# A change to a kernel

A Trainium2 kernel in Tile. Each change is traced through the code before it is run; then its result is given, and at the end why.

## The inputs

From the reference program:

~~~python
D_MODEL = 1024
BATCH = 1
SEQ = 512
DEPTH = 1
CHUNK = 64
LEFT_CHUNKS = 8
BAND = LEFT_CHUNKS + 1
N_HEADS = 16
HEAD_DIM = 64
D_ATTN = N_HEADS * HEAD_DIM
MAX_REL = 128
D_RNN = D_MODEL
N_RG_BLOCKS = 16
RG_BLOCK = D_RNN // N_RG_BLOCKS
CONV_W = 4
RG_C = 8.0
D_FF = ((8 * D_MODEL // 3 + 255) // 256) * 256
IN_COLS = 3 * D_ATTN + 2 * D_RNN + 2 * D_MODEL
EPS = 1e-6
NEG_INF = -1e30
kernel_name = "hybrid_chunked_attn_rglru_gated_block"
_drawn_inputs = setup_inputs
def setup_inputs(seed: int = 0) -> dict:
    key = jax.random.key(seed)
    ks = jax.random.split(key, 20)
    L = DEPTH
    def nrm(k, shape, fan_in):
        return jax.random.normal(k, shape, jnp.float32) * (fan_in ** -0.5)
    x = jax.random.normal(ks[0], (BATCH, SEQ, D_MODEL), jnp.float32)
    norm_mix_g = 1.0 + 0.05 * jax.random.normal(ks[1], (L, D_MODEL), jnp.float32)
    w_in = nrm(ks[2], (L, D_MODEL, IN_COLS), D_MODEL)
    b_merge = 0.01 * jax.random.normal(ks[3], (L, 2 * D_MODEL), jnp.float32)
    rel_table = 0.5 * jax.random.normal(ks[4], (L, N_HEADS, 2 * MAX_REL + 1), jnp.float32)
    w_attn_out = nrm(ks[5], (L, D_ATTN, D_MODEL), D_ATTN)
    conv_w = nrm(ks[6], (L, CONV_W, D_RNN), CONV_W)
    conv_b = 0.01 * jax.random.normal(ks[7], (L, D_RNN), jnp.float32)
    w_rg_r = nrm(ks[8], (L, N_RG_BLOCKS, RG_BLOCK, RG_BLOCK), RG_BLOCK)
    b_rg_r = 0.01 * jax.random.normal(ks[9], (L, D_RNN), jnp.float32)
    w_rg_i = nrm(ks[10], (L, N_RG_BLOCKS, RG_BLOCK, RG_BLOCK), RG_BLOCK)
    b_rg_i = 0.01 * jax.random.normal(ks[11], (L, D_RNN), jnp.float32)
    u = jax.random.uniform(ks[12], (L, D_RNN), jnp.float32, 0.9, 0.999)
    a0 = u ** (1.0 / RG_C)
    rg_lambda = jnp.log(a0) - jnp.log1p(-a0)
    w_rnn_out = nrm(ks[13], (L, D_RNN, D_MODEL), D_RNN)
    w_o = nrm(ks[14], (L, D_MODEL, D_MODEL), D_MODEL)
    norm_ffn_g = 1.0 + 0.05 * jax.random.normal(ks[15], (L, D_MODEL), jnp.float32)
    w_ffn_in = nrm(ks[16], (L, D_MODEL, 2 * D_FF), D_MODEL)
    w_ffn_out = nrm(ks[17], (L, D_FF, D_MODEL), D_FF)
    final_norm_g = 1.0 + 0.05 * jax.random.normal(ks[18], (D_MODEL,), jnp.float32)
    return {"x": x, "norm_mix_g": norm_mix_g, "w_in": w_in, "b_merge": b_merge,
            "rel_table": rel_table, "w_attn_out": w_attn_out, "conv_w": conv_w,
            "conv_b": conv_b, "w_rg_r": w_rg_r, "b_rg_r": b_rg_r, "w_rg_i": w_rg_i,
            "b_rg_i": b_rg_i, "rg_lambda": rg_lambda, "w_rnn_out": w_rnn_out, "w_o": w_o,
            "norm_ffn_g": norm_ffn_g, "w_ffn_in": w_ffn_in, "w_ffn_out": w_ffn_out,
            "final_norm_g": final_norm_g}
def setup_inputs(seed=0):
    import zlib
    import numpy as np
    out = dict(_drawn_inputs(seed))
    spreads = {}
    factors = {'norm_mix_g': 2.9,
     'b_merge': 25.827,
     'conv_b': 3.199,
     'b_rg_r': 38.212,
     'b_rg_i': 34.542,
     'norm_ffn_g': 4.39}
    for name, (base, spread) in spreads.items():
        noise = np.random.default_rng([zlib.crc32(name.encode()), seed]).standard_normal(out[name].shape)
        drawn = base * np.exp(spread * noise) if base else spread * noise
        out[name] = __import__('jax').numpy.asarray(drawn.astype(out[name].dtype))
    for name, factor in factors.items():
        out[name] = (out[name] * factor).astype(out[name].dtype)
    return out
~~~

## The kernel

This version passes the check below. Parts that the changes do not touch are left out, as marked.

~~~python
from contextlib import ExitStack
import concourse.bass as bass
import concourse.tile as tile
from concourse import mybir
from concourse._compat import with_exitstack
from concourse.masks import make_identity
F32 = mybir.dt.float32
F32R = mybir.dt.float32r
AF = mybir.ActivationFunctionType
ALU = mybir.AluOpType
PSUM = bass.MemoryType.PSUM
P = 128
D = 1024
S = 512
# ... lines 15 to 18 left out
DFF = 2816
FT = DFF // P
# ... lines 21 to 28 left out
CW = 256
N_PLAIN = 2
# ... lines 31 to 36 left out
def block_kernel(ctx: ExitStack, tc: tile.TileContext, x, norm_mix_g, w_in, b_merge, rel_table,
                 w_attn_out, conv_w, conv_b, w_rg_r, b_rg_r, w_rg_i, b_rg_i, rg_lambda,
                 w_rnn_out, w_o, norm_ffn_g, w_ffn_in, w_ffn_out, final_norm_g, out):
# ... lines 40 to 64 left out
    def mm3(o, sh, sl, mh, ml, start, stop, parts=False):
        pe.matmul(o, sh, mh, start=start, stop=False, skip_group_check=parts)
        pe.matmul(o, sh, ml, start=False, stop=False, skip_group_check=parts)
        pe.matmul(o, sl, mh, start=False, stop=stop, skip_group_check=parts)
    def split(hi, lo, src):
        act.activation(hi, src, AF.Copy)
        dve.tensor_sub(lo, src, f(hi))
    def split_pair(o, src):
        split(o[:, 0], o[:, 1], src)
    def cols(src, col, width=CW):
        return (src, col, width)
    chunks = []
    index = {}
    def plan(name, *parts, rows=0, kts=KT):
        index[name] = len(chunks)
        chunks.append((name, parts, rows, kts))
    for j in range(0, KT, 2):
        plan(f"xr{j}", cols(w_in, C_XR + j * P))
        plan(f"gr{j}", cols(w_in, C_GR + j * P))
        if j < 4:
            plan(f"ga{j}", cols(w_in, C_GA + j * P))
        plan(f"gb{j}", cols(w_in, C_GB + j * P))
    def plan_qk(pr):
        plan(f"qk{pr}", cols(w_in, C_Q + pr * P, P), cols(w_in, C_K + pr * P, P))
    v_groups = ((0, 3), (1, 2))
    v_kinds = ("w11", "t1", "t2", "w22", "t3", "w21", "t4")
    plan_qk(0)
    plan_qk(1)
    for j in range(0, KT, 2):
        plan(f"yb{j}", cols(w_rnn_out, j * P))
    for kind in v_kinds:
        plan(f"v_{kind}")
    for pr in range(2, HEADS // 2):
        plan_qk(pr)
    for j in (4, 6):
        plan(f"ga{j}", cols(w_in, C_GA + j * P))
    for j in range(0, KT, 2):
        plan(f"ya{j}", cols(w_attn_out, j * P))
    o_kinds = ("w11", "w21", "t1", "t2", "w22", "t3", "t4")
    for kind in o_kinds:
        plan(f"o_{kind}")
    f_units = [f"f{w}{n}" for n in range(3) for w in "gu"]
    f_first = ("w11", "w21", "t4", "t1", "t2", "w22", "t3")
    for unit in f_units:
        for kind in f_first if unit == f_units[0] else v_kinds:
            plan(f"{unit}_{kind}")
    plain, paired = list(range(N_PLAIN)), list(range(N_PLAIN, FT // 2))
    def plan_out(cc, i):
        plan(f"fo{cc}_{i}", cols(w_ffn_out, cc * S, S), rows=2 * i * P, kts=2)
    def plan_block(kind, i):
        plan(f"{kind}_{i}", rows=2 * i * P)
    for i in range(FT // 2):
        plan_out(0, i)
    for i in plain[:-2]:
        plan_out(1, i)
    for i in paired:
        plan_block("t12", i)
    for kind in ("t3b", "t4"):
        for i in paired:
            plan_block(kind, i)
    for i in plain[-2:]:
        plan_out(1, i)
    made = []
    whole, every = slice(0, CW), slice(0, S)
    raws = {}
    extra = {}
    def load(name, k):
        _, parts, rows, kts = chunks[index[name]]
        wide = sum(width for *_, width in parts)
        n = min(4 * CW // wide, kts - k)
        at = rows + k * P
        raw = out_raw_home(name) if name[:2] == "fo" else wp.tile([P, n, wide], F32, tag="raw", bufs=3, name=f"raw_{name}_{k}")
        to = 0
        for src, col, width in parts:
            sp.dma_start(out=raw[:, :, to:to + width],
                         in_=src[at:at + n * P, col:col + width].rearrange("(k p) e -> p k e", p=P))
            to += width
        raws[name, k] = raw
    barrier = ["o_w11"]
    spare = [None]
    out_count = [0]
    out_room = [None]
    raw_count = [0]
    def out_raw_home(name):
        n = raw_count[0] = raw_count[0] + (out_room[0] is not None)
        pl, bufs = (out_room[0], 1) if n % 4 == 2 else (wp, 3)
        return pl.tile([P, 2, S], F32, tag="raw", bufs=bufs, name=f"raw_{name}")
    def out_home(name):
        n = out_count[0] = out_count[0] + 1
        pl, bufs = (wp, 4) if n % 7 in (1, 2, 3, 4) else (out_room[0], 3)
        return pl.tile([P, 2, 2, S], F32R, tag="whl", bufs=bufs, name=f"whl_{name}")
    lows = []
# ... lines 157 to 165 stand in the diff
    for g in groups:
        for kind in ("t1", "t2", "t3", "t4"):
            t = dr.tile([P, len(g), S], F32, name=f"out_{kind}_{g[0]}")
            for n, i in enumerate(g):
                out_t[kind, i] = t, n
    def out_t_at(kind, i):
        t, n = out_t[kind, i]
        return t[:, n]
    def out_rows(g, kh, half):
        rows = w_ffn_out[2 * g[0] * P:2 * (g[-1] + 1) * P, half * S:half * S + S]
        return rows.rearrange("(i k p) n -> k p i n", k=2, p=P)[kh]
    def out_copy(kind, g):
        tc.keep_in_program_order(sp.dma_start(out=out_t[kind, g[0]][0][:], in_=out_rows(g, *{"t1": (0, 1), "t2": (1, 1), "t3": (1, 1), "t4": (1, 0)}[kind])))
    def out_add(kind, g, after=None):
        if after is not None:
            cell = cp.tile([P, NT], F32, tag="lsum", bufs=2, name=f"cell_{kind}_{g[0]}")
            tc.keep_in_program_order(pool.tensor_copy(cell[:, 0:1], after))
        what = {"t1": lambda: out_rows(g, 0, 0), "t3": lambda: out_rows(g, 0, 1),
                "t2": lambda: out_t["t1", g[0]][0][:], "t4": lambda: out_t["t2", g[0]][0][:]}[kind]()
        tc.keep_in_program_order(pool.dma_start(out=out_t[kind, g[0]][0][:], in_=what, accum_op=ALU.add, max_dma_last_dim=4096))
    copies = [(out_copy, kind, g) for kinds in (("t1", "t3"), ("t2",), ("t4",)) for g in groups for kind in kinds]
    adds = [(out_add, kind, g) for kinds in (("t1", "t3"), ("t2",), ("t4",)) for g in groups for kind in kinds]
    def step(todo, n=1, **more):
        for _ in range(min(n, len(todo))):
            what, *of = todo.pop(0)
            what(*of, **more)
    def out_sums(name, rows):
        kind, i = name.split("_")
        i = int(i)
        if kind == "t4":
            hl = spare[0].tile([P, 2, S], F32R, tag="act", bufs=13, name=f"whl_{name}")
        else:
            hl = out_home(name)
        if kind == "t4":
            if i not in t4_raw:
                raw = out_raw_home(name)
                for n, i_ in enumerate(paired[i - paired[0]:][:2]):
                    sp.dma_start(out=raw[:, n], in_=out_t_at("t4", i_))
                    t4_raw[i_] = raw[:, n]
            raw = t4_raw[i]
        else:
            raw = out_raw_home(name)
        if kind == "t12":
            sp.dma_start(out=raw[:, 0], in_=out_t_at("t1", i))
            sp.dma_start(out=raw[:, 1], in_=out_t_at("t2", i))
        elif kind == "t3b":
            sp.dma_start(out=raw[:, 0], in_=out_t_at("t3", i))
            sp.dma_start(out=raw[:, 1], in_=w_ffn_out[rows + P:rows + 2 * P, S:])
        else:
# ... lines 215 to 220 stand in the diff
    v_t1, v_t2 = [], []
    def v_raw(kind, kh, half, u):
        raw = wp.tile([P, 2, S], F32, tag="raw", bufs=3, name=f"raw_v_{kind}_{kh}{half}{u}")
        at = kh * S + u * CW
        for n, gr in enumerate(v_groups[half]):
            sp.dma_start(out=raw[:, :, n * CW:(n + 1) * CW],
                         in_=w_in[at:at + CW, C_V + gr * CW:C_V + (gr + 1) * CW].rearrange("(k p) e -> p k e", p=P))
        return raw[:]
    def v_weight_sums(u):
        b11, b12, b22 = v_raw("t", 0, 0, u), v_raw("t", 0, 1, u), v_raw("t", 1, 1, u)
        t1, t2 = (aw.tile([P, 2, S], F32, tag="v", bufs=4, name=f"v_t{n}_{u}")[:] for n in (1, 2))
        dve.tensor_sub(t1, b12, b11)
        dve.tensor_sub(t2, b22, t1)
        v_t1.append(t1)
        v_t2.append(t2)
    def v_weights(kind):
        hl = [wp.tile([P, 2, 2, S], F32R, tag="whl", bufs=4, name=f"whl_v_{kind}_{u}") for u in range(2)]
        for u in range(2):
            if kind == "t1":
                src = v_t1[u]
            elif kind in ("t2", "t4"):
                src = v_t2[u]
            elif kind == "t3":
                src = v_raw(kind, 0, 0, u)
                tc.keep_in_program_order(dve.tensor_sub(src, v_t2[u], src))
            else:
                src = v_raw(kind, int(kind[1]) - 1, int(kind[2]) - 1, u)
                if kind == "w21":
                    dve.tensor_sub(v_t2[u], src, v_t2[u])
            split(hl[u][:, 0], hl[u][:, 1], src)
        return lambda part, k: hl[k // 2][:, part, k % 2]
    kept_sums = {(w, n): dr.tile([2, P, D], F32, name=f"{w}_t{n}") for w, n in (("o", 1), ("o", 2), ("f", 1), ("f", 2), ("f", 3))}
    kept_parts = {(w, n): dr.tile([2, P, 2 * D], F32, name=f"{w}_hl{n}") for w, n in (("o", 3), ("o", 4), ("f", 4))}
    def kept_block(dst, w, kh, half, u):
        at = kh * S + u * CW
        sp.dma_start(out=dst, in_={"o": w_o, "f": w_ffn_in}[w][at:at + CW, half * S:half * S + S].rearrange("(k p) e -> p k e", p=P))
    def sums_kept(pl, w, u):
        tiles = [pl.tile([P, 2, S], F32R, tag=f"b{n}", name=f"{w}_b{n}_{u}")[:] for n in range(4)]
        b11, b12, b21, b22 = (f(b) for b in tiles)
        for n, b in enumerate((b11, b12, b21, b22)):
            kept_block(b, w, n // 2, n % 2, u)
        tc.keep_in_program_order(dve.tensor_sub(b12, b12, b11))
        dve.tensor_sub(b22, b22, b12)
        dve.tensor_sub(b11, b22, b11)
        dve.tensor_sub(b21, b21, b22)
        for n, b in ((1, b12), (2, b22), (3, b11)):
            if (w, n) in kept_sums:
                sp.dma_start(out=kept_sums[w, n][u], in_=b.rearrange("p k e -> p (k e)"))
        for n, hi, lo in ((3, tiles[1], tiles[0]), (4, tiles[3], tiles[2])):
            if (w, n) not in kept_parts:
                continue
            act.activation(hi, f(lo), AF.Copy)
            dve.tensor_sub(lo, f(lo), f(hi))
            for part, o in enumerate((hi, lo)):
                sp.dma_start(out=kept_parts[w, n][u][:, part * D:(part + 1) * D], in_=f(o).rearrange("p k e -> p (k e)"))
    o_room = []
    def kept_weights(w, kind):
        if (w, kind) == ("f", "t4"):
            hl = [[sums_room.tile([P, 2, S], F32R, tag=f"t{1 + u}{part}", bufs=1, name=f"whl_f_t4_{u}{part}") for part in range(2)]
                  for u in range(2)]
            for u in range(2):
                for part in range(2):
                    ins = sp.dma_start(out=f(hl[u][part][:]).rearrange("p k e -> p (k e)"), in_=kept_parts[w, 4][u][:, part * D:(part + 1) * D])
                    if u == part == 0:
                        tc.keep_in_program_order(ins)
            return lambda part, k: hl[k // 2][part][:, k % 2]
        pl, bufs = (o_room[0], 2) if w == "o" and kind in ("w11", "t2", "t4") else (wp, 4)
        hl = [pl.tile([P, 2, 2, S], F32R, tag="whl", bufs=bufs, name=f"whl_{w}_{kind}_{u}") for u in range(2)]
        for u in range(2):
            if kind[0] == "t" and (w, int(kind[1])) in kept_parts:
                sp.dma_start(out=f(hl[u][:]).rearrange("p a k e -> p (a k e)"), in_=kept_parts[w, int(kind[1])][u])
                continue
            raw = wp.tile([P, 2, S], F32, tag="raw", bufs=3, name=f"raw_{w}_{kind}_{u}")
            if kind[0] == "w":
                kept_block(raw[:], w, int(kind[1]) - 1, int(kind[2]) - 1, u)
            else:
                sp.dma_start(out=raw[:].rearrange("p k e -> p (k e)"), in_=kept_sums[w, int(kind[1])][u])
            split(hl[u][:, 0], hl[u][:, 1], raw[:])
        return lambda part, k: hl[k // 2][:, part, k % 2]
    f_sums, f_loads, room = {}, [0], []
    def f_side(unit):
        return S if unit[2] != "2" else (DFF - 4 * S) // 2
    def f_raw(unit, kind, kh, side, u):
        wide = f_side(unit)
        f_loads[0] += 1
        pl, bufs = (room[0], 1) if f_loads[0] % 4 == 0 and room else (wp, 3)
        raw = pl.tile([P, 2, S], F32, tag="raw", bufs=bufs, name=f"raw_{unit}_{kind}_{kh}{side}{u}")
        at, col = kh * S + u * CW, "gu".index(unit[1]) * DFF + int(unit[2]) * 2 * S + side * wide
        sp.dma_start(out=raw[:, :, 0:wide], in_=w_ffn_in[at:at + CW, col:col + wide].rearrange("(k p) e -> p k e", p=P))
        return raw[:, :, 0:wide]
    def f_sum(unit, n, u, a, b):
        t = f_sums[n, u] = sums_room.tile([P, 2, S], F32, tag=f"t{n}{u}", bufs=1, name=f"t{n}_{unit}_{u}")[:, :, 0:f_side(unit)]
        return dve.tensor_sub(t, a, b)
    def f_weights(unit, kind):
        hl = [wp.tile([P, 2, 2, S], F32R, tag="whl", bufs=4, name=f"whl_{unit}_{kind}_{u}")[:, :, :, 0:f_side(unit)]
              for u in range(2)]
        srcs = []
        for u in range(2):
            if kind in ("t1", "t4"):
                src = f_sums[1 if kind == "t1" else 2, u]
            elif kind == "t2":
                tc.keep_in_program_order(f_sum(unit, 2, u, f_raw(unit, kind, 1, 1, u), f_sums[1, u]))
                src = f_sums[2, u]
            elif kind == "t3":
                src = f_raw(unit, kind, 0, 0, u)
                tc.keep_in_program_order(dve.tensor_sub(src, f_sums[2, u], src))
            else:
                src = f_raw(unit, kind, int(kind[1]) - 1, int(kind[2]) - 1, u)
            if kind == "w11":
                tc.keep_in_program_order(f_sum(unit, 1, u, f_raw(unit, kind, 0, 1, u), src))
            if kind == "w21":
                dve.tensor_sub(f_sums[2, u], src, f_sums[2, u])
            if kind in ("w11", "w21"):
                split(hl[u][:, 0], hl[u][:, 1], src)
            else:
                srcs.append(src)
        for u, src in enumerate(srcs):
            split(hl[u][:, 0], hl[u][:, 1], src)
        return lambda part, k: hl[k // 2][:, part, k % 2]
    def prefetch(n):
        while len(made) < min(n, len(chunks), index.get(barrier[0], len(chunks))):
            name, parts, rows, kts = chunks[len(made)]
            if name[:2] == "v_":
                made.append(v_weights(name[2:]))
                continue
            if name[:2] == "o_" or name[:3] == f_units[0]:
                made.append(kept_weights(name[0], name.split("_")[1]))
                continue
            if name[:3] in f_units:
                made.append(f_weights(*name.split("_")))
                continue
            if not parts:
                made.append(out_sums(name, rows))
                continue
            tiles = []
            wide = sum(width for *_, width in parts)
            step = 4 * CW // wide
            for k in range(0, kts, step):
                n_ = min(step, kts - k)
                if name in extra:
                    hl = extra[name].tile([P, 2, n_, wide], F32R, tag="whl", bufs=4, name=f"whl_{name}_{k}")
                elif name[:2] == "fo":
                    hl = out_home(name)
                else:
                    hl = wp.tile([P, 2, n_, wide], F32R, tag="whl", bufs=4, name=f"whl_{name}_{k}")
# ... lines 366 to 373 stand in the diff
        prefetch(index[name] + 1 + ahead)
        if index[name] + 1 == len(made):
            low_parts()
        return made[index[name]]
    def project(o, whl, c, xs, lo=0, hi=S):
        n = len(xs)
        for k in range(n):
            at = slice(c * P, (c + 1) * P)
            mm3(o[:, lo:hi], whl(0, k, at), whl(1, k, at),
                xs[k][:, 0, lo:hi], xs[k][:, 1, lo:hi], k == 0, k == n - 1)
    xt = [nm.tile([P, D], F32, name=f"x{t}") for t in range(NT)]
    for t in range(2):
        sp.dma_start(out=xt[t][:], in_=x[t * P:(t + 1) * P, :])
    idle = tg_.tile([P, S], mybir.dt.bfloat16, tag="tg", name="idle")
    dve.memset(idle[:], 0.0)
    busy = ps.tile([P, S], F32, tag="mm", bufs=4, name="busy")
    for _ in range(16):
        pe.matmul(busy[:], idle[:, 0:P], idle[:], start=True, stop=True)
    gm_r = nm.tile([8, P], F32, name="gm_r")
    act.dma_start(out=gm_r[:], in_=norm_mix_g.rearrange("(t p) -> t p", p=P))
    ident = cp.tile([P, P], F32, name="ident")
    make_identity(nc, ident[:])
    eps_t = cp.tile([P, 1], F32, name="eps_t")
    dve.memset(eps_t[:], EPS)
    warm = cp.tile([P, 1], F32, name="warm")
    act.activation(warm[:], eps_t[:], AF.Sqrt)
    load("xr0", 0)
    load("xr0", 4)
    for t in range(2, NT):
        sp.dma_start(out=xt[t][:], in_=x[t * P:(t + 1) * P, :])
    load("gr0", 0)
    wrg_raw = nm.tile([P, 8, 2, 64], F32, name="wrg_raw")
    for n, w in enumerate((w_rg_r, w_rg_i)):
        pairs = w.rearrange("(t two) d e -> two d t e", two=2)
        sp.dma_start(out=wrg_raw[0:64, :, n, :], in_=pairs[0])
        sp.dma_start(out=wrg_raw[64:128, :, 1 - n, :], in_=pairs[1])
    vr = nm.tile([NV, P], F32, name="vr")
    pool.dma_start(out=vr[V_CW:V_CW + 32, :], in_=conv_w.rearrange("w (t p) -> (w t) p", p=P))
    for at, vec, n in ((V_CB, conv_b, 8), (V_BR, b_rg_r, 8), (V_LAM, rg_lambda, 8), (V_BM, b_merge, 16),
                       (V_GF, norm_ffn_g, 8)):
        pool.dma_start(out=vr[at:at + n, :], in_=vec.rearrange("(t p) -> t p", p=P))
    for n in range(2):
        pool.dma_start(out=vr[V_BI:V_BI + 8, (1 - n) * 64:(1 - n) * 64 + 64],
                       in_=b_rg_i.rearrange("(t two p) -> two t p", two=2, p=64)[n])
    tab = nm.tile([HEADS, 2 * MAXREL + 1], F32, name="tab")
    act.dma_start(out=tab[:], in_=rel_table)
    def rstd(ssq, name):
        sd = cp.tile([P, 1], F32, tag="sd", bufs=4, name=f"sd_{name}")
        act.activation(sd[:], ssq, AF.Sqrt, bias=eps_t[:], scale=1.0 / D)
        rs = cp.tile([P, 1], F32, tag="rs", bufs=4, name=f"rs_{name}")
        dve.reciprocal(rs[:], sd[:])
        return rs
    def norm_half(pl, src, ssq, g, dst, half, name, whole_of, then=None, between=None, order=(0, 2, 4, 6), banks=None):
        xs = []
        for i in range(2):
            t = 2 * half + i
            rs = rstd(ssq[t], f"{name}{t}")
            xsc = pl.tile([P, D], F32, tag="xs", bufs=2, name=f"xs_{name}{t}")
            dve.tensor_scalar(xsc[:], src[t][:], rs[:, 0:1], None, ALU.mult)
            xs.append(xsc)
        if then:
            act.activation(warm[:], rs[:], then)
        for jp in order:
            if between:
                between(jp)
            pts = (banks(jp) if banks else
                   [ps.tile([P, 256], F32, tag=tag, bufs=2, name=f"pt_{name}{half}_{jp + j}") for j, tag in enumerate("ts")])
            pts = [pt[:, 0:256] for pt in pts]
            for i in range(2):
                for j in range(2):
                    pe.transpose(pts[j][:, i * P:(i + 1) * P], xs[i][:, (jp + j) * P:(jp + j + 1) * P], ident[:])
            parted = dst(jp, 0, half) is not None
            if parted:
                for j in range(2):
                    act.activation(dst(jp + j, 0, half), pts[j], AF.Identity, scale=g[:, jp + j:jp + j + 1])
                for j in range(2):
                    dve.scalar_tensor_tensor(dst(jp + j, 1, half), pts[j], g[:, jp + j:jp + j + 1],
                                             f(dst(jp + j, 0, half)), ALU.mult, ALU.subtract)
            for j in range(2):
                act.activation(whole_of(jp + j, half), pts[j], AF.Identity, scale=g[:, jp + j:jp + j + 1])
# ... lines 454 to 469 left out
    def softplus_neg():
# ... lines 471 to 474 left out
        act.activation(e[:], al[:], AF.Exp, scale=-1.0)
        e2 = cp.tile([P, 8], F32, name="sp_e2")
        dve.tensor_scalar(e2[:], e[:], 2.0, None, ALU.add)
# ... lines 478 to 484 left out
        pool.tensor_scalar(poly[:], s2[:], 1.0 / 17, 1.0 / 15, ALU.mult, ALU.add)
        for c in (13, 11, 9, 7, 5, 3):
            pool.tensor_mul(poly[:], poly[:], s2[:])
            pool.tensor_scalar(poly[:], poly[:], 1.0 / c, None, ALU.add)
        pool.tensor_mul(poly[:], poly[:], s2[:])
        pool.tensor_scalar(poly[:], poly[:], 1.0, None, ALU.add)
# ... lines 491 to 503 left out
    def rstds(half):
# ... lines 505 to 510 left out
        act.activation(sd[:, 0:1], q[:, 0:1], AF.Sqrt, bias=eps_t[:], scale=1.0 / D)
# ... lines 512 to 515 left out
        dve.tensor_tensor_reduce(junk[:, high], b[:, high], b[:, high], 1.0, 0.0, ALU.mult, ALU.add, q[:, 2:3])
        dve.tensor_scalar(q[:, 3:4], q[:, 2:3], 1.0 / D, EPS, ALU.mult, ALU.add)
        act.activation(sd[:, 1:2], q[:, 1:2], AF.Sqrt, bias=q[:, 3:4], scale=1.0 / D)
        return sd, rs
    def scaled_rows(half, i, xs, rs, at, eng=None):
        dst, src = xs[i][:, at], xt[2 * half + i][:, at]
        if eng is act:
            act.activation(dst, src, AF.Copy, scale=rs[:, i:i + 1])
# ... lines 524 to 535 left out
    def turned(half, xs, jp):
# ... lines 537 to 540 left out
        for j in range(2):
            act.activation(part_of(jp + j, 0, half), pts[j][:], AF.Identity, scale=gm[:, jp + j:jp + j + 1])
# ... lines 543 to 545 left out
    def part_of(k, part, half):
        return xnT[k][:, part, half * 256:half * 256 + 256]
    def chunk_in_parts(name):
        tiles = [wp.tile([P, 2, 4, CW], F32R, tag="whl", bufs=4, name=f"whl_{name}_{k}") for k in (0, 4)]
        def part(k, n, eng):
# ... lines 551 to 553 left out
            hi, lo, src = tiles[k // 4][:, 0, at], tiles[k // 4][:, 1, at], raws[name, k - k % 4][:, at]
            act.activation(hi, src, AF.Copy)
            eng.tensor_sub(lo, src, f(hi))
# ... lines 557 to 559 left out
        return part
# ... lines 561 to 572 left out
    def gate_weights():
        raw = wrg_raw[:].rearrange("p t a e -> p t (a e)")
        act.activation(wrg[:, 0], raw, AF.Copy)
        pool.tensor_sub(wrg[:, 1], raw, f(wrg[:, 0]))
# ... lines 577 to 614 left out
        src = ext_d[h:h + 1, 0:S]
# ... lines 616 to 623 left out
    def conv_in(j, po_xr):
        xc = rw.tile([P, S], F32, tag="xc", name=f"xc{j}")
        tap = vc[:, V_CW + 24 + j:V_CW + 25 + j]
        act.activation(xc[:], po_xr[:], AF.Identity, bias=vc[:, V_CB + j:V_CB + j + 1], scale=tap)
        return xc
    def conv_taps(j, po_xr, xc):
        for d in range(1, 4):
            at = V_CW + 8 * (3 - d) + j
            dve.scalar_tensor_tensor(xc[:, d:S], po_xr[:, 0:S - d], vc[:, at:at + 1], xc[:, d:S], ALU.mult, ALU.add)
    def conv_out(j, xc):
        xch = rw2.tile([P, 2, S], F32R, tag="xch", name=f"xch{j}")
        act.activation(xch[:, 0], xc[:], AF.Copy)
# ... lines 636 to 641 left out
    def gelu_in(j, po_gr):
        g = rw.tile([P, S], F32, tag="g", name=f"g{j}")
        act.activation(g[:], po_gr[:], AF.Square, scale=(GELU_C * GELU_A) ** 0.5)
        dve.scalar_tensor_tensor(g[:], g[:], GELU_C, po_gr[:], ALU.add, ALU.mult)
        return g
    def gelu_out(g, po_gr):
        act.activation(g[:], g[:], AF.Tanh)
        dve.scalar_tensor_tensor(g[:], g[:], 1.0, po_gr[:], ALU.add, ALU.mult)
# ... lines 650 to 653 left out
    def rnn_gate_products(j, xch, tag):
        pos = [ps.tile([P, S], F32, tag=tag, bufs=4 if tag == "mm" else 2, name=f"rg{j}_{n}") for n in range(2)]
        for n, (wp_, xp) in enumerate(((0, 0), (1, 0), (0, 1))):
            for po, rows in zip(pos, (slice(0, HD), slice(HD, P))):
                ins = pe.matmul(po[:], wrg[rows, wp_, j], xch[rows, xp], start=n == 0, stop=n == 2)
# ... lines 659 to 661 left out
    def rnn_gates(j, xc, pos, g):
        gates = []
        for n in range(2):
            gt = rw.tile([P, S], F32, tag=f"gt{n}", bufs=(2, 3)[n], name=f"gt{j}_{n}")
            for blk, po in enumerate(pos):
                at = (blk + n) % 2 * HD
                act.activation(gt[blk * HD:blk * HD + HD], po[at:at + HD], AF.Tanh,
                               bias=hb[at:at + HD, 8 * n + j:8 * n + j + 1], scale=0.5)
# ... lines 670 to 674 left out
        act.activation(u, tr[:], AF.Tanh, bias=sp2[:, j:j + 1], scale=sp2[:, j:j + 1])
        act.activation(tr[:], tr[:], AF.Exp, bias=spm4[:, j:j + 1], scale=spm4[:, j:j + 1])
        dve.scalar_tensor_tensor(u, tr[:], 1.0, u, ALU.add, ALU.mult)
        a = rw.tile([P, S], F32, tag="a", bufs=3, name=f"a{j}")
        pool.tensor_scalar(a[:], u, -1.0, 1.0, ALU.mult, ALU.add)
        dve.scalar_tensor_tensor(u, u, 2.0, u, ALU.subtract, ALU.mult)
        dve.scalar_tensor_tensor(ti[:], ti[:], 1.0, xc[:], ALU.add, ALU.mult)
        return j, u, a, ti, g
    def rnn_scan(j, u, a, ti, g):
        dve.scalar_tensor_tensor(ti[:], ti[:], 0.5, u, ALU.mult, ALU.mult)
        dve.tensor_tensor_scan(u, a[:], ti[:], 0.0, ALU.mult, ALU.add)
# ... lines 686 to 689 left out
        act.activation(o[:, 0], u, AF.Copy)
# ... lines 691 to 695 left out
    def gates_of(j):
# ... lines 697 to 700 left out
        act.activation(u_pairs[-1][:], u_pairs[-1][:], AF.Sqrt, scale=-1.0)
# ... lines 702 to 721 left out
    def gate(w, j):
        po = tile_of(f"g{'ab'[w]}{j - j % 2}", j % 2, "t" if j < 2 and w == 0 else "mm")
        act.activation((ta, zB)[w][j], po[:], AF.Tanh, bias=hb[:, 16 + 8 * w + j:17 + 8 * w + j], scale=0.5)
# ... lines 725 to 768 left out
    def q_tile(pr):
# ... lines 770 to 772 left out
        for e in range(2):
            own, other = halves(e)
            src = backwards(po[own, :])
            act.activation(blocks(q[own, e]), src, AF.Copy, scale=0.125)
            dve.scalar_tensor_tensor(blocks(q[other, e]), src, 0.125, blocks(f(q[own, e])), ALU.mult, ALU.subtract)
        qk[pr] = [q]
    def k_tile(pr):
# ... lines 780 to 783 left out
        for e in range(2):
            own, other = halves(e)
            act.activation(kh[own, e], po[own, :], AF.Copy)
            dve.tensor_sub(kl[own, e], po[own, :], f(kh[own, e]))
            act.activation(kh[other, e], po[own, :], AF.Copy)
# ... lines 789 to 799 left out
    def x_block(half, kh, part):
        return xn_all[:, 4 * kh:4 * kh + 4, part, half * 256:half * 256 + 256]
    def x_sums():
        s, s3 = (zp.tile([P, 4, 256], F32, tag="late", bufs=2, name=f"v_s{n}")[:] for n in (1, 3))
        out = {}
        def parted(key, src):
            pl, tag = (aw, "v") if key == "s4" else (aw2, "pt")
            hi, lo = (pl.tile([P, 4, 256], F32R, tag=tag, bufs=4, name=f"v_{key}{n}") for n in "hl")
            split(hi[:], lo[:], src)
            out[key] = hi, lo
# ... lines 810 to 814 left out
        add, sub = dve.tensor_add, dve.tensor_sub
        chain(s, (add, x_block(1, 0, 0), x_block(1, 1, 0)), (add, x_block(1, 0, 1)), (add, x_block(1, 1, 1)))
# ... lines 817 to 819 left out
        chain(s3, (sub, x_block(0, 0, 0), x_block(1, 0, 0)), (add, x_block(0, 0, 1)), (sub, x_block(1, 0, 1)))
        chain(s, (sub, x_block(0, 1, 0), s), (add, x_block(0, 1, 1)))
# ... lines 822 to 832 left out
    def v_all(sums):
# ... lines 834 to 836 left out
        def product(banks, kind, rows, start):
            w = weights(f"v_{kind}")
            for a in range(2):
                for k in range(4):
                    if isinstance(rows, str):
                        hi, lo = (o[:, k, a * P:(a + 1) * P] for o in out[rows])
                    else:
                        hi, lo = (x_block(*rows, part)[:, k, a * P:(a + 1) * P] for part in range(2))
                    mm3(banks[a][:], hi, lo, w(0, k), w(1, k), start and k == 0, k == 3, parts=True)
        def keep(o, banks):
            for a in range(2):
                act.activation(o[:, a], banks[a][:], AF.Copy)
        def given(half, side, src):
            for a in range(2):
                for n, gr in enumerate(v_groups[side]):
                    v = vs[gr][2 * half + a]
                    split(v[:, :, 0::3], v[:, :, 1:3], src(a)[:, n * CW:(n + 1) * CW].rearrange("p (a b d) -> p a b d", a=2, b=2))
# ... lines 854 to 864 left out
        product(z_, "t1", "s1", True)
        keep(z1, z_)
        parted("s4", s)
        product(x_, "t2", "s2", False)
# ... lines 869 to 872 left out
        product(x_, "t3", "s3", False)
# ... lines 874 to 880 left out
    def scores(h):
# ... lines 882 to 897 left out
        for qb in range(NT):
# ... lines 899 to 901 left out
            dve.tensor_tensor_reduce(prob[qb][:], scs[qb][:, 0:w], bias[:, S - w:S], -1.0, 3e38, ALU.add, ALU.min, nmax[:, qb:qb + 1])
            act.activation(prob[qb][:], prob[qb][:], AF.Exp, bias=nmax[:, qb:qb + 1], scale=-1.0, accum_out=lsum[:, qb:qb + 1])
# ... lines 904 to 908 left out
    def transposed(h, prob):
        pp = [aw2.tile([P, 2, S], F32R, tag="pt", bufs=4, name=f"pp{h}_{i}") for i in range(3)]
        for i, kbs in enumerate(((0,), (1,), (2, 3))):
# ... lines 912 to 917 left out
            split(pp[i][:, 0, 0:n], pp[i][:, 1, 0:n], pt[:, 0:n])
# ... lines 919 to 922 left out
    def weigh(h, pp):
# ... lines 924 to 929 left out
        for kb in range(NT):
            i, lo, n = ((0, 0, 512), (1, 0, 384), (2, 0, 256), (2, 256, 128))[kb]
            st = vs[pr // 2][kb][:, pr % 2, 2 * e:2 * e + 2].rearrange("p a d -> p (a d)")
            for part in range(2):
                pe.matmul(po[:, S - n:S], st, pp[i][:, part, lo:lo + n], start=kb == 0 and part == 0, stop=kb == NT - 1 and part == 1)
        act.activation(acc[own, :], po[other, :], AF.Copy)
        dve.tensor_add(acc[own, :], po[own, :], acc[own, :])
        if e == 1:
# ... lines 938 to 940 left out
            split(blocks(o[:, 0]), blocks(o[:, 1]), backwards(acc[:]))
# ... lines 942 to 952 left out
    for j in range(KT):
# ... lines 954 to 959 left out
        dve.scalar_tensor_tensor(zB[j], zB[j], 1.0, po[:], ALU.add, ALU.mult)
# ... lines 961 to 980 left out
    for j in range(KT):
        py = mm_tile(f"po_ya{j}")
        project(py, weights(f"ya{j - j % 2}", 2 if j >= 4 else 1), j % 2, aT)
        dve.scalar_tensor_tensor(ta[j], ta[j], 1.0, py[:], ALU.add, ALU.mult)
        dve.tensor_add(ta[j], ta[j], zB[j])
        at = low_ if j < 4 else every
        split(mT[j][:, 0, at], mT[j][:, 1, at], ta[j][:, at])
        step(adds, j < 10 - len(ADDS_AT), after=f(mT[j][:, 0, 0:1]))
        if j < 4:
            s3 = tg_.tile([P, 256], F32, tag="tg", name=f"ms3_{j}")
            dve.tensor_sub(s3[:], ta[j][:, low_], ta[j][:, high_])
            split(msT[j][:, 0, high_], msT[j][:, 1, high_], s3[:])
        else:
# ... lines 994 to 998 left out
            split(msT[i][:, 0, low_], msT[i][:, 1, low_], ta[i][:, low_])
# ... lines 1000 to 1013 left out
    def hn_at(k, part, half):
        return bl[k // 4, half][:, part, k % 4] if (k // 4, half) in bl else None
# ... lines 1016 to 1019 left out
    def o_product(banks, kind, rows, start):
        w = weights(f"o_{kind}", 2)
        src, kh, half = m_rows[rows]
        for a in range(2):
            toks = slice(half * 256 + a * P, half * 256 + (a + 1) * P)
            for k in range(4):
                mm3(banks[a][:], src[:, 4 * kh + k, 0, toks], src[:, 4 * kh + k, 1, toks], w(0, k), w(1, k),
                    start and k == 0, k == 3, parts=True)
    def o_add(banks, half, cc, last=False):
        for a in range(2):
            t = 2 * half + a
            hs = ht[t][:, cc * S:(cc + 1) * S]
            ins = dve.scalar_tensor_tensor(hs, banks[a][:], 0.5, hs, ALU.mult, ALU.add)
# ... lines 1033 to 1037 left out
    def o_rows(half):
        for a in range(2):
            t = 2 * half + a
            q = cp.tile([P, 1], F32, tag="ssq", bufs=4, name=f"hsq{t}")
            dve.tensor_reduce(q[:], q2[t][:], mybir.AxisListType.X, ALU.add)
# ... lines 1043 to 1056 left out
    o_product(oz, "t1", "s1", True)
    o_add(oz, 1, 1)
    tc.keep_in_program_order(act.activation(warm[:], eps_t[:], AF.Sqrt))
    o_product(ox, "t2", "s2", False)
# ... lines 1061 to 1064 left out
    o_product(ox, "t3", "s3", False)
# ... lines 1066 to 1079 left out
    f_rows = {"w11": (0, 0), "w21": (1, 0), "t4": (1, 1), "t1": "s1", "t2": "s2", "w22": "s4", "t3": "s3"}
    def f_product(banks, unit, kind, start, ahead=1, of=(0, 1), ks=range(4)):
        w = weights(f"{unit}_{kind}", ahead)
        rows = f_rows[kind]
        src = bt[rows] if isinstance(rows, str) else bl[rows]
        for a in of:
            at = slice(a * P, (a + 1) * P)
            for k in ks:
                mm3(banks[a], src[:, 0, k, at], src[:, 1, k, at], w(0, k), w(1, k), start and k == 0, k == 3, parts=True)
# ... lines 1089 to 1093 left out
    def kept(o, banks):
        for a in range(2):
            act.activation(o[a], banks[a], AF.Copy)
# ... lines 1097 to 1109 left out
    def turns_of(n, sg):
        def turn(side, i):
# ... lines 1112 to 1115 left out
            act.activation(act_tile(j // 2)[:, j % 2], pt[:], AF.Copy)
# ... lines 1117 to 1119 left out
        for _ in range(min(n, len(turns))):
# ... lines 1121 to 1144 left out
    def x_sum(n, op, in0, in1):
        for i in range(2):
# ... lines 1147 to 1149 left out
            split(bt[n][:, 0, 2 * i:2 * i + 2], bt[n][:, 1, 2 * i:2 * i + 2], own_half(n, i))
# ... lines 1151 to 1160 left out
    f_product(fz, "fg0", "t1", True)
    kept(z1, fz)
    f_product(fx, "fg0", "t2", False)
# ... lines 1164 to 1166 left out
    f_product(fx, "fg0", "t3", False)
# ... lines 1168 to 1170 left out
    def split_act(i):
        o = act2[i]
        if i == 0:
            hi = acp.tile([P, 2, S], F32R, tag="act", bufs=13, name=f"act_hi{i}")
        else:
            hi = sums_room.tile([P, 2, S], F32R, tag=("t10", "t11", "t20", "t21")[i - 1], bufs=1, name=f"act_hi{i}")
        lo = acp.tile([P, 2, S], F32R, tag="act", bufs=13, name=f"act_lo{i}")
        act.activation(hi[:], o[:], AF.Copy)
        (dve if i > 2 else pool).tensor_sub(lo[:], o[:], f(hi[:]))
        for c in range(2):
            actT[2 * i + c] = (hi[:, c], lo[:, c])
# ... lines 1182 to 1184 left out
    for unit in f_units[1:]:
# ... lines 1186 to 1198 left out
        after = {"w11": x1[0][:, 0:1], "t1": z1[0][:, 0:1], "t2": x2[0][:, 0:1], "w22": sg[0, 1][:, 0:1]}
# ... lines 1200 to 1203 left out
        f_product(fz, unit, "t1", True)
        kept(z1, fz)
        spare_work("t1")
        turn()
        f_product(fx, unit, "t2", False)
        kept(x2, fx)
        spare_work("t2")
# ... lines 1211 to 1219 left out
        f_product(fx, unit, "t3", False)
# ... lines 1221 to 1240 left out
    def a_first(i):
        o, left[i] = act2[i], pair_tile(i, "left")
        split(left[i][:, :, 0], left[i][:, :, 1], o[:, :, 0:256])
    def a_sums(i):
# ... lines 1245 to 1251 left out
        split(right_[i][:, :, 0], right_[i][:, :, 1], s[:])
    def a_second(i):
        split(left[i][:, :, 0], left[i][:, :, 1], act2[i][:, :, 0:256])
    def a_last(i):
        split(right_[i][:, 0, 0], right_[i][:, 0, 1], act2[i][:, 1, 256:])
    def out_pair(o, t, i, w, start=False, at=every):
        for c in range(2):
            toks = slice(t * P, (t + 1) * P)
            mm3(o, actT[2 * i + c][0][:, toks], actT[2 * i + c][1][:, toks], w(0, c, at), w(1, c, at),
                start and c == 0, False, parts=True)
    def out_block(o, lhs, which, a, w, k, start, at=every):
        toks = slice(a * P, (a + 1) * P)
        mm3(o, lhs[:, which, 0, toks], lhs[:, which, 1, toks], w(0, k, at), w(1, k, at), start, False, parts=True)
    def h_add(cc, t, po, at=every, less=False):
        hs = ht[t][:, cc * S + at.start:cc * S + at.stop]
        (dve.tensor_sub if less else dve.tensor_add)(hs, *((hs, po) if less else (po, hs)))
    def h_sum(cc, t, po, i, at=every):
# ... lines 1269 to 1273 left out
    def h_scale(cc, t, at=every):
# ... lines 1275 to 1278 left out
    parts = {}
    def out_norm(t, i):
        part = cp.tile([P, 1], F32, tag="part", bufs=5, name=f"part{t}_{i}")
        dve.tensor_scalar(part[:], osq[t][:, i:i + 1], 1.0 / D, parts[t][:, 0:1] if i else EPS, ALU.mult, ALU.add)
        parts[t] = part
    def h_norm(t, i):
        o = scaled[t]
        sd = cp.tile([P, 1], F32, tag="sd", bufs=4, name=f"osd{t}")
        act.activation(sd[:], osq[t][:, i:i + 1], AF.Sqrt, bias=parts[t][:], scale=1.0 / D)
        rs = cp.tile([P, 1], F32, tag="rs", bufs=4, name=f"ors{t}")
        dve.reciprocal(rs[:], sd[:])
        act.activation(o[:, 0:384], o[:, 0:384], AF.Copy, scale=rs[:, 0:1])
# ... lines 1291 to 1296 left out
        for _ in range(min(n, len(todo))):
            todo.pop(0)()
    with tc.manual_schedule(engines={mybir.EngineType.PE, mybir.EngineType.DVE, mybir.EngineType.Activation}):
        po = [bank("mm", f"po_out0_{t}") for t in range(NT)]
        firsts = [lambda i=i: a_first(i) for i in paired]
        sums = [lambda i=i: a_sums(i) for i in paired]
        for i in plain:
            w = weights(f"fo0_{i}", 2 + 2 * (i == plain[-1]))
# ... lines 1305 to 1322 left out
        last_pairs = paired[-3:]
        def two_sided(one, two, then=None):
            held_ = []
            for n, i in enumerate(paired):
# ... lines 1327 to 1336 left out
        def p_one(n, i):
            pw[i] = weights(f"fo0_{i}", 4 if n < 4 else 2)
# ... lines 1339 to 1343 left out
            if i == paired[-1]:
# ... lines 1345 to 1362 left out
        todo = [lambda i=i: a_second(i) for i in paired]
        qq = [bank("t", f"q_out{a}") for a in range(2)]
        def t_one(n, i):
            spread(sums, 1)
            pw[i] = weights(f"t12_{i}", min(4, len(paired) - 1 - n))
            for a in range(2):
                out_block(pq[a][:], right_[i], 0, a, pw[i], 1, False)
            if i == paired[-1]:
                for a in range(2):
                    h_add(1, a, pq[a][:], less=True)
                weights(f"t3b_{paired[1]}", 0)
# ... lines 1374 to 1380 left out
        weights(f"t3b_{paired[-1]}", 0)
        if plain[:-2]:
            h_add(1, 3, po[3][:, CW:S], slice(CW, S))
        for i in paired:
            a_last(i)
        weights(f"t4_{paired[3]}", 0)
        g_fin = acp.tile([P, D], F32, tag="act", bufs=13, name="g_fin")
        pool.dma_start(out=g_fin[:], in_=final_norm_g.partition_broadcast(P))
        ws = [weights(f"t3b_{i}", 0) for i in paired]
        pairs_ = list(zip(ws, paired))
        for some in (pairs_[:-6], pairs_[-6:]):
# ... lines 1392 to 1394 left out
            if some is not pairs_ and len(some) == 6:
                for a in range(2):
                    h_add(1, 2 + a, pq[a][:], less=True)
                weights(f"t4_{paired[-1]}", 0)
# ... lines 1399 to 1405 left out
        for a in range(2):
            for i in paired:
# ... lines 1408 to 1412 left out
    with tc.manual_schedule(engines={mybir.EngineType.PE, mybir.EngineType.DVE}):
        pieces = [*((t, every) for t in range(3)), (3, slice(0, CW)), (3, slice(CW, S))]
        last = bank("t", "po_last")
        for n, (t, at) in enumerate(pieces):
# ... lines 1417 to 1431 left out
_INS = ["x", "norm_mix_g", "w_in", "b_merge", "rel_table", "w_attn_out", "conv_w", "conv_b", "w_rg_r", "b_rg_r",
        "w_rg_i", "b_rg_i", "rg_lambda", "w_rnn_out", "w_o", "norm_ffn_g", "w_ffn_in", "w_ffn_out", "final_norm_g"]
# ... lines 1434 to 1450 left out
~~~

## The check

Each version is built for the chip and then run in the instruction-level simulator with its race detector on. The run must end, and the outputs must be finite and agree with the reference within bounds. A version can fail by a data race, a semaphore race, a deadlock, NaN or inf, wrong values, a read of memory that it has not written, or a refusal by the build. The simulator fills memory that was never written with NaN and refuses most reads of bytes that still belong to an earlier tile. Tile gives a tile its slot at its first write; tiles of one tag take their slots in the order in which the code first writes them, while other ready work may be reordered; a deadlock over slots is found when the kernel is built.

## Change 1, to the kernel above

~~~diff
--- before.py
+++ after.py
@@ -157,9 +157,15 @@
     def high_first(hi, lo, src):
         act.activation(hi, src, AF.Copy)
         lows.append(lambda: dve.tensor_sub(lo, src, f(hi)))
+    def split_added(hi, lo, src, whence):
+        act.activation(hi, src, AF.Copy)
+        act.activation(lo, src, AF.Copy, scale=-1.0)
+        for n, block in whence:
+            pool.dma_start(out=lo[:, n], in_=block, accum_op=ALU.add, max_dma_last_dim=4096)
     def low_parts(n=0):
         while len(lows) > n:
             lows.pop(0)()
+    added = [f"t12_{i}" for i in paired[1:]] + [f"fo0_{i}" for i in paired[3::2]] + [f"t3b_{i}" for i in paired[2:5]]
     t4_raw = {}
     groups = [paired[n:n + GROUP] for n in range(0, len(paired), GROUP)]
     out_t = {}
@@ -215,6 +221,10 @@
             low_parts()
             high_first(hl[:, 0], hl[:, 1], raw)
             return lambda part, k, at=every: hl[:, part, at]
+        if name in added:
+            split_added(hl[:, 0], hl[:, 1], raw[:], [(n, out_t_at(k_, i)) for n, k_ in enumerate(("t1", "t2"))] if kind == "t12" else
+                        [(0, out_t_at("t3", i)), (1, w_ffn_out[rows + P:rows + 2 * P, S:])])
+            return lambda part, k, at=every: hl[:, part, k, at]
         low_parts()
         high_first(hl[:, 0], hl[:, 1], raw[:])
         return lambda part, k, at=every: hl[:, part, k, at]
@@ -366,8 +376,12 @@
                 if (name, k) not in raws:
                     load(name, k)
                 raw = raws.pop((name, k))
-                low_parts()
-                split(hl[:, 0], hl[:, 1], raw[:])
+                if name in added:
+                    (src_, col, _), = parts
+                    split_added(hl[:, 0], hl[:, 1], raw[:], [(n, src_[rows + n * P:rows + n * P + P, col:col + S]) for n in range(2)])
+                else:
+                    low_parts()
+                    split(hl[:, 0], hl[:, 1], raw[:])
                 tiles.append(hl)
             made.append(lambda part, k, at, tiles=tiles, step=step: tiles[k // step][:, part, k % step, at])
     def weights(name, ahead=1):
~~~

### Trace

1. The hunks in order.
 - Hunk 1 adds `split_added`: two ScalarE copies, into `hi` and `lo`, then accumulating Pool DMAs into `lo[:, n]`. It also adds the list `added`. No tag or shape is new.
 - Hunk 2 (`out_sums`) sends some `t12` and `t3b` blocks through `split_added` and returns before `low_parts()`; the buffers are `hl` (tag `whl`) and `raw`.
 - Hunk 3 (`prefetch`) sends some `fo0` chunks through it. The call to `low_parts()` now stands only in the other branch.

2. The membership of `added`. `FT // 2` is 11 and `N_PLAIN` is 2, so `paired` is 2..10. The list holds t12_3..t12_10, fo0_5, fo0_7, fo0_9, and t3b_4, t3b_5, t3b_6. t12_2, t3b_2, t3b_3 and t3b_7..10 stay with `high_first`. `added` is built before any call to `prefetch` that is printed, and `paired` exists by then.

3. Arithmetic of `split_added`. `hi` is the float32r rounding of `src`, and `lo` is first the rounding of `-src`. With a rounding that is symmetric in sign this is `-hi`. Adding the fp32 block gives `src - hi`, the value the old subtraction gave. Does the accumulating DMA accept a float32r destination? The Trainium skill (DMA: Bandwidth & Descriptors) says that a float32r destination always casts, and that cast and accumulate both belong to the GpSimd queue. The issuing engine is `pool`, so the engine is legal. Whether the cast comes before the addition is not stated there; this remains a small numerical uncertainty.

4. Do the added blocks match `raw`? For fo0_5, `rows` is 1280, `wide` is 512 and `step` is 1024 // 512 = 2, so there is one trip. `load` places rows 1280..1407 in `raw[:, 0]` and 1408..1535 in `raw[:, 1]`. The list gives n = 0 and 1 with the same rows and columns 0..511. The unpacking of `parts` works, since `plan_out` gives exactly one part. For t12_3, index 0 is `t1` and index 1 is `t2`, as the two `sp.dma_start` lines have it. For t3b_4, index 0 is `t3`, and index 1 is rows 1152..1279 with columns 512..1023, again the same as `raw[:, 1]`. Each block is [128, 512], equal to `lo[:, n]`. The indices agree.

5. Ordering of the accumulate. Could the DMA meet the ScalarE write of `lo`, or a matmul read? Both are accesses of the same tile `hl`, and the dependency tracking puts semaphores between them. The two DMAs of one tile write disjoint halves, `lo[:, 0]` and `lo[:, 1]`, so neither accumulate can lose the other's bytes. The DRAM blocks `t1`, `t2` and `t3` are also tiles, so a read follows the accumulating writes in `out_add`, given that those are traced earlier; the `raw` loads already depended on the same trace order.

6. The deferred low parts. `high_first` writes only `hi` and puts `dve.tensor_sub(lo, src, f(hi))` into `lows`. What empties that list? The printed places are the `low_parts()` calls in `out_sums`, the one in `prefetch`, and in `weights` the lines `if index[name] + 1 == len(made): low_parts()`. Before the change each following `out_sums` block flushed its predecessor, so only the newest made block could be pending. An added block now leaves the predecessor pending.

7. The `fo0` part of this. `fo0` chunks use `split`, not `high_first`, and are planned before every t12 block. At fo0_5, fo0_7 and fo0_9 `lows` is empty, so the missing flush in hunk 3 has nothing to lose.

8. The `t3b` part. At the end of `t_one` the line `weights(f"t3b_{paired[1]}", 0)` makes t3b_2 and t3b_3. Creating t3b_3 flushes t3b_2, and then `index + 1 == len(made)` flushes t3b_3, since the t12 calls stop at t12_10: `min(4, 9 - 1 - n)` is 1 at n = 7 and 0 at n = 8. `weights(f"t3b_{paired[-1]}", 0)` later makes 4..10; 4, 5 and 6 leave nothing pending, 7..9 are flushed by their successors and 10 by the equality. This part holds.

9. The `t12` part, by hand. Let fo0_10 have index q; then t12_2 is q+1 and t12_3 is q+2.
 - `p_one(7, 9)` calls `weights("fo0_9", 2)`, index q-1, and `prefetch(q+2)` makes t12_2. Its `lo` goes pending. The equality asks q == q+2, which is false.
 - `p_one(8, 10)` calls `weights("fo0_10", 2)` and `prefetch(q+3)` makes t12_3. Formerly this flushed t12_2. t12_3 is now in `added`, so nothing is flushed; the equality asks q+1 == q+3, false.
 - `t_one(0, 2)` calls `weights("t12_2", 4)` and `prefetch(q+6)` makes t12_4, 5 and 6, all added. The equality asks q+2 == q+6, false.

10. The use follows at once: `out_block(pq[a][:], right_[i], 0, a, pw[i], 1, False)` reads `w(1, k, at)` with k = 1, which is `hl[:, 1, 1]` of `whl_t12_2`. Its only writer is the lambda still sitting in `lows`. In trace order the matmul comes before any write of these bytes under this tile, so no semaphore can order it after one. The slot comes from tag `whl`, which rotates, so the bytes are a former tile's or never written.

11. Could another line flush t12_2 in between? Lines 1327 to 1336 and 1345 to 1362, the rest of `two_sided` and the end of `p_one`, are left out. A call such as `weights` for t12_3 with 0 ahead would give the equality. No printed line does it, and `p_one` already prefetches t12_3 without one, unlike `t_one`, whose capped look-ahead needs its explicit t3b call.

12. Later trips. The next `t_one` calls add only added blocks. At n = 4 the call has ahead 4 and makes t12_10; the equality first holds at n = 8, where the low part of t12_2 would finally be traced, long after its matmuls.

13. Weighing. The order and the indices of the new DMAs close; the rounding inside the accumulate is a lesser doubt. The fault met first is the low half of `whl_t12_2`, read by a matmul before its deferred subtraction is issued, on every schedule unless an omitted line flushes it. The forecast is a read of bytes that this tile never wrote.

Verdict before the run: it reads memory that it has not written, or goes out of bounds (chance of passing: 32 in 100).

### Result

The version read memory that it had not written, or went out of bounds.

~~~text
RuntimeError: Attempt to read data for sbuf tensor whl_t12_2_7123 (id: 887) accessed memory that's potentially conflicting with
  - whl_fo0_4_6931 (line 155, id: 860)
~~~

## Trying a fix

Steps 9 and 10 already found this. The refused read is of `whl_t12_2_7123` (id 887); the bytes still belong to `whl_fo0_4_6931` (line 155, id 860), the rotating slot's former tile. The repair must flush `lows` before an added block.

~~~diff
--- before.py
+++ after.py
@@ -223,4 +223,5 @@
             return lambda part, k, at=every: hl[:, part, at]
         if name in added:
+            low_parts()
             split_added(hl[:, 0], hl[:, 1], raw[:], [(n, out_t_at(k_, i)) for n, k_ in enumerate(("t1", "t2"))] if kind == "t12" else
                         [(0, out_t_at("t3", i)), (1, w_ffn_out[rows + P:rows + 2 * P, S:])])
@@ -378,4 +379,5 @@
                 raw = raws.pop((name, k))
                 if name in added:
+                    low_parts()
                     (src_, col, _), = parts
                     split_added(hl[:, 0], hl[:, 1], raw[:], [(n, src_[rows + n * P:rows + n * P + P, col:col + S]) for n in range(2)])
~~~

Making t12_3 again issues the subtraction of t12_2, at the place where the passing kernel issued it and before `out_block` reads the tile. The same call in `prefetch` finds an empty list at the fo0 chunks and only restores the invariant. The accumulating DMAs into float32r halves stay as they were; their rounding, or a wait on the Pool queue that the first stop hid, is the remaining risk, smaller than the chance that the kernel now passes. Chance of passing: 77 in 100.

The patched version passed the check.

The run confirms that tracing the pending subtraction when t12_3 is made cures the fault in the simulator; the patched version was not run on a chip. All accumulating DMAs of the change stay. The patch gives up only the longer deferral that the fault had brought. The call in `prefetch` was not run alone, and by the printed lines `lows` is empty at its chunks, so the run does not prove that it is needed.

## Why change 1 failed

The deciding rule is the stated check: the simulator refuses most reads of bytes that still belong to an earlier tile, and this matmul's read is one of them. In the passing kernel, making t12_3 ran `low_parts()` and so traced the pending subtraction of t12_2 before its first matmul. A chip would be harmed too: by the code, the product would use the low half left by the slot's former tile. The size of that error was not measured.

The trace in hindsight. The forecast was right. Steps 9 and 10 decided it and hold. Step 11 rested on left-out lines of `two_sided` and `p_one`; the result shows that none of them flushes t12_2 before the read. Step 10 left the slot's former owner open, although `out_home` gives it: fo0_4 is its call 5 and t12_2 its call 12, both 5 modulo 7, so both go to `out_room[0]`, where 3 buffers serve 5, 6 and 7 and call 12 takes the slot of 5. The doubt of step 3 about a float32r destination under accumulation is settled for the simulator, within the check's bounds, since the patched version keeps those DMAs; for the chip it stays open.

To carry over. When a new branch returns before a call that empties a list of deferred writes, find the last item queued before that branch is taken and check which call traces its write before its first read.
